# Transformer layer with spatial gating, stick-breaking attention and a convolutional gated feed-forward

A Trainium2 kernel in Tile, and a series of changes to it. Each change is traced through the code, then its result is given.

The kernel runs one layer over 2176 token columns (128 sample, 2048 prompt). The first phase projects six pieces into queries, keys, values and gate rows with split high and low F32R products on TensorE, and stores them to DRAM scratch cut along the token axis. The second phase runs prompt and sample attention units in a software pipeline: `weigh` takes sigmoids on ScalarE and reverse running products on VectorE, and a `gating` generator fills in between. Later phases mix the branches and run the feed-forward. Pools with tagged slots hold the tiles, tracked tile dependencies supply the semaphores, and `load` chains each prefetch behind the previous one.

## The inputs

The reference program's inputs, by name, type and shape:

~~~text
x_prompt: float32 [1, 2048, 1024]
x_sample: float32 [8, 16, 1024]
cache_sb_k: float32 [1, 8, 512, 8, 64]
cache_sb_v: float32 [1, 8, 512, 8, 64]
cache_ffn_conv: float32 [1, 8, 2, 5632]
w_in: float32 [1, 1024, 2560]
g_pre_mix: float32 [1, 1024]
ln_v_g: float32 [1, 512]
ln_v_b: float32 [1, 512]
w_spatial: float32 [1, 4, 128, 128]
b_spatial: float32 [1, 4, 128]
g_out_a: float32 [1, 512]
g_out_b: float32 [1, 512]
w_out: float32 [1, 1024, 1024]
g_post_mix: float32 [1, 1024]
g_pre_ffn: float32 [1, 1024]
w_up: float32 [1, 1024, 5632]
conv_w: float32 [1, 3, 5632]
conv_b: float32 [1, 5632]
w_down: float32 [1, 2816, 1024]
g_post_ffn: float32 [1, 1024]
~~~

## The kernel

This version passes the check below. Parts that the changes do not touch are left out, as marked.

~~~python
from contextlib import ExitStack
import concourse.bass as bass
import concourse.tile as tile
from concourse import mybir
from concourse._compat import with_exitstack
F32 = mybir.dt.float32
F32R = mybir.dt.float32r
AF = mybir.ActivationFunctionType
ALU = mybir.AluOpType
PSUM = bass.MemoryType.PSUM
DRAM = bass.MemoryType.DRAM
P = 128
D = 1024
KD = D // P
SEQ = 2048
NSAMP = 128
NB, NS = 8, 16
TOK = SEQ + NSAMP
NTT = TOK // P
SGW = 512
HEADS, HD = 8, 64
PAST = 512
DFF = 2816
NF = DFF // P
EPS = 1e-6
PIECES = [(0, 384), (384, 384), (768, 384), (1152, 384), (1536, 384), (1920, 256)]
FBLK = [(0, 362, 364), (722, 364, 364), (1448, 364, 364)]
PAIRS = [0, 4, 1, 5, 2, 6, 3, 7]
FGROUPS = [5, 5, 4, 4, 4]
NPART = 2
TAIL = 470
C_GPM, C_GOM, C_GPF, C_GOF = 0, 8, 16, 24
C_GA, C_GB = 32, 36
C_CW = 40
C_CB = C_CW + 3 * 2 * NF
C_N = C_CB + 2 * NF
@with_exitstack
def hybrid_kernel(ctx: ExitStack, tc: tile.TileContext, a: dict):
    nc = tc.nc
    dma = nc.sync.dma_start
    loaded = []
    def load(out, in_):
        with ExitStack() as c:
            if loaded:
                c.enter_context(tc.issue_after(loaded[-1]))
            loaded.append(dma(out, in_).ins)
    cpool = ctx.enter_context(tc.tile_pool(name="const", bufs=1, reuse_waits="tile"))
    dpool = ctx.enter_context(tc.tile_pool(name="dram", bufs=1, space=DRAM))
    ident = cpool.tile([P, P], F32, name="ident")
    ones = cpool.tile([P, P], F32, name="ones")
    mhalf = cpool.tile([P, 8], F32, name="mhalf")
    cvec = cpool.tile([P, C_N], F32, name="cvec")
# ... lines 53 to 55 left out
    onesr = cpool.tile([P, P], F32R, name="onesr")
    nc.vector.tensor_copy(onesr, ones)
    masks = cpool.tile([P, NS], F32, name="masks")
    warm = cpool.tile([P, 1], F32, name="warm")
    nc.scalar.activation(warm, mhalf[:, 0:1], AF.Gelu_apprx_tanh)
    qs = cpool.tile([P, 2, 4, NSAMP], F32R, name="qs")
    ks = cpool.tile([P, 2, 4, NSAMP], F32R, name="ks")
    rall = cpool.tile([P, NTT], F32, name="rall")
    class Scratch:
        def __init__(self, name, shape, axis, cuts, dt=F32):
            self.axis, self.cuts, self.t = axis, cuts, []
            for i, (c0, c1) in enumerate(zip(cuts, cuts[1:])):
                sh = list(shape)
                sh[axis] = c1 - c0
                self.t.append(dpool.tile(sh, dt, name=f"{name}{i}").bitcast(F32))
        def parts(self, c0, c1):
            out = []
            for t, b0, b1 in zip(self.t, self.cuts, self.cuts[1:]):
                lo, hi = max(b0, c0), min(b1, c1)
                if lo < hi:
                    ix = [slice(None)] * self.axis + [slice(lo - b0, hi - b0)]
                    out.append((t[tuple(ix)], lo - c0, hi - c0))
            return out
    LATE = [0, PIECES[-1][0], TOK]
    q_s = [Scratch(f"q_s{f}_", [2, P, TOK], 2, LATE, F32R) for f in range(4)]
    k_s = [Scratch(f"k_s{f}_", [2, P, TOK], 2, LATE, F32R) for f in range(4)]
    v_s = Scratch("v_s", [TOK, 512], 0, LATE)
    va_s = Scratch("va_s", [TOK, 512], 0, LATE)
    na_s = Scratch("na_s", [2, 4, P, TOK], 3, [p[0] for p in PIECES] + [TOK], F32R)
    ob_s = Scratch("ob_s", [4, P, TOK], 2, [0, NSAMP] + [NSAMP + c * 512 for c in range(1, 5)])
    x1_s = Scratch("x1_s", [KD, P, TOK], 2, [0, 768, 1536, TOK])
    wpools = []
    chains = []
    def tick():
        for g in list(chains):
            if next(g, StopIteration) is StopIteration:
                chains.remove(g)
    def finish():
        while chains:
            tick()
    def store(out, in_, then=None, wait=1):
        def chain():
            for _ in range(wait):
                yield
            stores.append(dma(out, in_).ins)
            if then is not None:
                stored.add(then)
        chains.append(chain())
# ... lines 104 to 118 left out
    def split(pool, src, shape, tag, bufs=None):
        hi = pool.tile(shape, F32R, tag=tag + "hi", name=tag + "hi", bufs=bufs)
        lo = pool.tile(shape, F32R, tag=tag + "lo", name=tag + "lo", bufs=bufs)
        nc.scalar.copy(hi, src)
        nc.vector.tensor_tensor(out=lo, in0=src, in1=hi.bitcast(F32), op=ALU.subtract)
        return hi, lo
    def weights(src, keep=None, out=None):
        wpool = wpools[-1]
        n = src.shape[1]
        wr = wpool.tile([P, KD, P], F32, tag="wr", name="wr", bufs=2)[:, :n]
        if out is None:
            pool, tag, bufs = (*keep, 1) if keep else (wpool, "w", 3)
            out = [pool.tile([P, KD, P], F32R, tag=tag + t, name="w" + t, bufs=bufs)[:, :n] for t in ("hi", "lo")]
        hi, lo = out
        load(wr, src)
        nc.scalar.copy(hi, wr)
        nc.vector.tensor_tensor(out=lo, in0=wr, in1=hi.bitcast(F32), op=ALU.subtract)
        return hi, lo
    def sq_sum(pool, key, acc, src, first, n):
        sq = pool.tile([P, 4, 384 if key != "b" else 182], F32, tag="sq" + key, name="sq", bufs=1)
        nc.scalar.activation(sq[:, :, :n], src, AF.Square)
        nc.vector.tensor_add(sq[:, 0:2, :n], sq[:, 0:2, :n], sq[:, 2:4, :n])
        if first:
            nc.vector.tensor_add(acc[:, :n], sq[:, 0, :n], sq[:, 1, :n])
        else:
            nc.vector.tensor_add(sq[:, 0, :n], sq[:, 0, :n], sq[:, 1, :n])
            nc.vector.tensor_add(acc[:, :n], acc[:, :n], sq[:, 0, :n])
    def rstd_chain(pool, pspool, key, acc, n, width, shared=None, w=None):
# ... lines 147 to 150 left out
        out = pspool.tile([P, 512], F32, tag="st" + key, name="rb", bufs=1)
# ... lines 152 to 154 left out
        var = pool.tile([P, 4], F32, tag="var" + key, name="var", bufs=2)
# ... lines 156 to 158 left out
        r = pool.tile([P, 4], F32, tag="rstd" + key, name="rstd", bufs=2)
# ... lines 160 to 166 left out
        dg = pool.tile([P, 2, w], F32R, tag=tag, name="dg", bufs=1) if w else pool.tile(
# ... lines 168 to 183 left out
    def norm_chain(pool, pspool, key, src, nk, n, width):
        acc = pool.tile([P, 182], F32, tag="sqa" + key, name="sqa", bufs=1)
        for k0 in range(0, nk, 4):
            sq_sum(pool, key, acc, src[:, k0:k0 + 4, :n], k0 == 0, n)
            yield
        yield
        return (yield from rstd_chain(pool, pspool, key, acc, n, width, w=182))[1]
    def sq_step(pool, key, acc, src, first, n, eng=None):
        if first:
            nc.scalar.activation(acc[:, :n], src, AF.Square)
        else:
            sq = pool.tile([P, TAIL if key == "y" else 384], F32, tag="sq1" + key, name="sq1", bufs=2)
            nc.scalar.activation(sq[:, :n], src, AF.Square)
            (eng or nc.gpsimd).tensor_tensor(out=acc[:, :n], in0=acc[:, :n], in1=sq[:, :n], op=ALU.add)
    held = set()
    def lock(key):
        while key in held:
            yield
        held.add(key)
    def mm3(ps, whi, wlo, ahi, alo, start, stop):
        nc.tensor.matmul(ps, lhsT=whi, rhs=ahi, start=start, stop=False)
        nc.tensor.matmul(ps, lhsT=whi, rhs=alo, start=False, stop=False)
        nc.tensor.matmul(ps, lhsT=wlo, rhs=ahi, start=False, stop=stop)
    kqs = ExitStack()
    kq, first = [], {}
    def open_kq():
        kq.append(kqs.enter_context(tc.tile_pool(name="p2k", bufs=1, reuse_waits="tile", side="right")))
    def load_keys(t, h, part):
        src, o0, o1 = k_s[h // 2].parts(NSAMP, TOK)[part]
        for hl in range(2):
            load(t.bitcast(F32)[hl * 64:hl * 64 + 64, o0:o1], src[hl, (h % 2) * 64:(h % 2 + 1) * 64])
    def key_tile(h):
        slot = 2 if h == HEADS - 1 else h % 3
        return kq[slot // 2].tile([P, SEQ], F32R, tag=f"K{slot}", name="K2", bufs=1)
    def load_queries(h, pr):
        t = kq[0].tile([P, 2, 256], F32R, tag="Q", name="Q", bufs=5)
        for src, o0, o1 in q_s[h // 2].parts(NSAMP + pr * 256, NSAMP + (pr + 1) * 256):
            for hl in range(2):
                rows = slice(hl * 64, hl * 64 + 64)
                load(t.bitcast(F32)[rows, :, o0:o1],
                    src[:, (h % 2) * 64:(h % 2 + 1) * 64].rearrange("j p n -> p j n"))
        return t
    with ExitStack() as c1:
        one = c1.enter_context(tc.tile_pool(name="p1c", bufs=1, reuse_waits="tile"))
        two = c1.enter_context(tc.tile_pool(name="p1b", bufs=2, reuse_waits="tile"))
        gat = c1.enter_context(tc.tile_pool(name="p1g", bufs=2, reuse_waits="tile"))
        prep = ExitStack()
        pre = prep.enter_context(tc.tile_pool(name="p1x", bufs=3, reuse_waits="tile", side="right"))
        wpools.append(c1.enter_context(tc.tile_pool(name="w1", bufs=2, reuse_waits="tile")))
        late = c1.enter_context(tc.tile_pool(name="p1l", bufs=2, reuse_waits="tile"))
        ps1 = c1.enter_context(tc.tile_pool(name="p1ps", bufs=6, space=PSUM, reuse_waits="tile"))
        ps1s = c1.enter_context(tc.tile_pool(name="p1st", bufs=1, space=PSUM, reuse_waits="tile"))
        def prep_chain(pc, H):
            c0, n = pc
            hhi = late.tile([P, KD, 384], F32R, tag="hhi", name="hhi")
            hlo = late.tile([P, KD, 384], F32R, tag="hlo", name="hlo")
            H += [hhi, hlo]
            acc = pre.tile([P, 384], F32, tag="sqap", name="sqp", bufs=1)
            for k0 in range(0, KD, 4):
                x = pre.tile([P, 4, 384], F32, tag="x", name="x")
                for k in range(0, 4, 2):
                    load(x[:, k:k + 2, :n], a["xT"][:, k0 + k:k0 + k + 2, c0:c0 + n])
                for j in range(4):
                    k = k0 + j
                    g = cvec[:, C_GPM + k:C_GPM + k + 1]
                    nc.scalar.activation(hhi[:, k, :n], x[:, j, :n], AF.Copy, scale=g)
                    nc.vector.scalar_tensor_tensor(out=hlo[:, k, :n], in0=x[:, j, :n], scalar=g,
                                                   in1=hhi[:, k, :n].bitcast(F32), op0=ALU.mult, op1=ALU.subtract)
                    if j == 1:
                        yield
# ... lines 254 to 256 left out
            rb = late.tile([P, 384], F32, tag="rb", name="rb")
# ... lines 258 to 260 left out
        lng = one.tile([P, 2, 512], F32, name="lng")
        def load_consts():
            yield
            dma(lng, a["ln"])
            yield
            dma(masks, a["masks"])
        def piece_jobs(pi, H, Hn):
# ... lines 268 to 270 left out
            def when_ready(fn):
                def chain():
                    while len(H) < 4:
                        yield
                    fn()
                if len(H) < 4:
                    chains.append(chain())
                else:
                    fn()
            def feature(fw, evac):
                def run(w):
                    whi, wlo = w
                    ps = ps1.tile([P, 512], F32, tag="ps", name="psf")[:, :n]
                    for k in range(KD):
                        mm3(ps, whi[:, k], wlo[:, k], H[0][:, k, :n], H[1][:, k, :n], k == 0, k == KD - 1)
                        if k == 3:
                            tick()
                    evac(ps)
                return (lambda: weights(a["win_f"][fw])), run
            def token(which, evac):
                pss = []
                def fetch(k):
                    wk = gat.tile([P, 512], F32, tag="wk", name="wk", bufs=3)
                    load(wk, a["win_t"][which, k])
                    return split(gat, wk, [P, 512], "wk", bufs=3)
                def run(k, w):
                    whi, wlo = w
                    if k == 0:
                        pss.extend(ps1.tile([P, 512], F32, tag="ps", name="pst") for _ in range(ntile))
                    for i in range(ntile):
                        hi, lo = H[0][:, k, i * P:(i + 1) * P], H[1][:, k, i * P:(i + 1) * P]
                        nc.tensor.matmul(pss[i], lhsT=hi, rhs=whi, start=(k == 0), stop=False)
                        nc.tensor.matmul(pss[i], lhsT=hi, rhs=wlo, start=False, stop=False)
                        nc.tensor.matmul(pss[i], lhsT=lo, rhs=whi, start=False, stop=(k == KD - 1))
                    if k == KD - 1:
                        for i in range(ntile):
                            evac(i, pss[i])
                return [(lambda k=k: fetch(k), lambda w, k=k: run(k, w)) for k in range(KD)]
            def evac_va(i, ps):
                vt = gat.tile([P, 512], F32, tag="va", name="va", bufs=4)
                nc.scalar.activation(vt, ps, AF.Gelu_apprx_tanh, scale=H[2][:, i:i + 1])
                r0 = c0 + i * P
                def chain():
                    for _ in range(i):
                        yield
                    bst = two.tile([P, 6], F32, tag="bst", name="bst")
                    nc.vector.bn_stats(out=bst, in_=vt)
                    bag = two.tile([P, 2], F32, tag="bag", name="bag")
                    nc.vector.bn_aggr(out=bag, in_=bst)
                    ve = two.tile([P, 1], F32, tag="ve", name="ve")
                    nc.vector.tensor_scalar(out=ve, in0=bag[:, 1:2], scalar1=EPS, scalar2=None, op0=ALU.add)
                    rs = two.tile([P, 1], F32, tag="rs", name="rs")
                    nc.gpsimd.tensor_tensor(out=rs, in0=ve, in1=mhalf[:, 0:1], op=ALU.pow)
                    yield
                    nc.vector.tensor_scalar(out=vt, in0=vt, scalar1=bag[:, 0:1], scalar2=rs[:, 0:1],
                                            op0=ALU.subtract, op1=ALU.mult)
                    nc.vector.tensor_tensor(out=vt, in0=vt, in1=lng[:, 0], op=ALU.mult)
                    yield
                    nc.vector.tensor_tensor(out=vt, in0=vt, in1=lng[:, 1], op=ALU.add)
                    if r0 == 0:
                        dma(a["o_sgv"], vt)
                    store(va_s.parts(r0, r0 + P)[0][0], vt)
                chains.append(chain())
            def evac_v(i, ps):
                r0 = c0 + i * P
                vt = gat.tile([P, 512], F32, tag="vt", name="vt")
                nc.scalar.activation(vt, ps, AF.Copy, scale=H[2][:, i:i + 1])
                store(a["o_v"][r0:r0 + P], vt)
                store(v_s.parts(r0, r0 + P)[0][0], vt)
            def evac_qk(ft, ps):
                isq, f = ft < 4, ft % 4
                tf = late.tile([P, 384], F32, tag="tf", name="tf")
                thl = late.tile([P, 2, 384], F32R, tag="thl", name="thl", bufs=3)[:, :, :n]
                if isq:
                    nc.vector.scalar_tensor_tensor(out=tf[:, :n], in0=ps, scalar=HD ** -0.5, in1=H[3][:, :n],
                                                   op0=ALU.mult, op1=ALU.mult)
                else:
                    nc.vector.tensor_tensor(out=tf[:, :n], in0=ps, in1=H[3][:, :n], op=ALU.mult)
                    store(a["o_kT"][f * P:(f + 1) * P, c0:c0 + n], tf[:, :n])
                nc.scalar.copy(thl[:, 0], tf[:, :n])
                nc.vector.tensor_tensor(out=thl[:, 1], in0=tf[:, :n], in1=thl[:, 0].bitcast(F32), op=ALU.subtract)
                store((q_s if isq else k_s)[f].parts(c0, c0 + n)[0][0].rearrange("h p n -> p h n"),
                      thl.bitcast(F32), (ft, pi))
                if c0 == 0:
                    nc.vector.tensor_copy((qs if isq else ks)[:, :, f], thl[:, :, :NSAMP].bitcast(F32))
                if ft == 4 and Hn is not None:
                    chains.append(prep_chain(PIECES[pi + 1], Hn))
            jobs += token(1, lambda i, ps: when_ready(lambda: evac_va(i, ps)))
            jobs += token(0, lambda i, ps: when_ready(lambda: evac_v(i, ps)))
            for ft in (4, 5, 6, 7, 0, 1, 2, 3):
                jobs.append(feature(ft, lambda ps, ft=ft: evac_qk(ft, ps)))
            return jobs
        jobs = []
        H = H0 = []
        for pi in range(len(PIECES)):
            Hn = [] if pi + 1 < len(PIECES) else None
            jobs += piece_jobs(pi, H, Hn)
            if Hn is not None:
                H = Hn
        def early():
            while len(H) < 4:
                yield
            prep.close()
# ... lines 374 to 399 left out
    with ExitStack() as c2:
        fil = c2.enter_context(tc.tile_pool(name="p2f", bufs=1, reuse_waits="tile"))
        c2.push(kqs)
        two = c2.enter_context(tc.tile_pool(name="p2b", bufs=2, reuse_waits="tile"))
        kq.append(two)
        psz = c2.enter_context(tc.tile_pool(name="p2z", bufs=3, space=PSUM, reuse_waits="tile"))
        pst = c2.enter_context(tc.tile_pool(name="p2t", bufs=2, space=PSUM, reuse_waits="tile"))
        pso = c2.enter_context(tc.tile_pool(name="p2o", bufs=1, space=PSUM, reuse_waits="tile"))
        psf = c2.enter_context(tc.tile_pool(name="p2g", bufs=2, space=PSUM, reuse_waits="tile"))
        def weigh(W, step, fill, hide, carry):
            s = two.tile([P, 1024], F32, tag="s", name="s", bufs=4)
            S = two.tile([P, 1032], F32, tag="S", name="S", bufs=3)
            for c0 in range(0, W, step):
                cn = min(step, W - c0)
                z = psz.tile([P, 512], F32, tag="z", name="z")[:, :cn]
                fill(z, c0, cn)
                nc.scalar.activation(s[:, c0:c0 + cn], z, AF.Sigmoid)
                if hide and c0 + cn == W:
                    hide(s)
                nc.gpsimd.tensor_scalar(out=S[:, c0:c0 + cn], in0=s[:, c0:c0 + cn], scalar1=-1.0, scalar2=1.0,
                                        op0=ALU.mult, op1=ALU.add)
            if carry is None:
                nc.gpsimd.memset(S[:, W:W + 1], 1.0)
            else:
                nc.gpsimd.tensor_copy(S[:, W:W + 1], carry)
            R = S[:, 0:W][:, ::-1]
            nc.vector.tensor_tensor_scan(out=R, data0=R, data1=R, initial=1.0 if carry is None else carry,
                                         op0=ALU.mult, op1=ALU.bypass)
            nc.vector.tensor_tensor(out=s[:, :W], in0=s[:, :W], in1=S[:, 1:W + 1], op=ALU.mult)
            return s, S
        loaded.append(stores[-1])
        units = []
        obs = fil.tile([P, 4, NSAMP], F32, name="obs")
        def sample_unit(b):
            W = PAST + NS
            H = W // 2
            st = {}
            def pre():
                qb = [fil.tile([P, KD * P], F32R, tag=t, name="qb", bufs=2)[:, :640] for t in ("xh", "xl")]
                for hl in range(2):
                    nc.gpsimd.memset(qb[hl].bitcast(F32), 0.0)
                    for g in range(2):
                        rows = slice(g * 64, g * 64 + 64)
# ... lines 443 to 445 left out
                vnew = fil.tile([P, 512], F32, tag="va", name="vnew", bufs=2)[:NS]
                load(vnew, v_s.parts(b * NS, (b + 1) * NS)[0][0])
                vc = fil.tile([P, 4, 512], F32, tag="ub", name="vc", bufs=2)
                k = []
                for c in range(2):
                    k0, k1 = c * H, min((c + 1) * H, PAST)
                    n = k1 - k0
                    kr = fil.tile([P, 4 * H], F32, tag="xr", name="kr").rearrange("p (k n) -> p k n", k=4)[:, :, :n]
                    load(kr, a["ckT"][b][:, :, k0:k1])
                    hi, lo = (fil.tile([P, 4 * H], F32R, tag=f"fw{2 * c + i}", name=f"ck{i}").rearrange(
# ... lines 456 to 465 left out
            def weights_():
                qb, k = st["k"]
                def fill(z, c0, cn):
                    hi, lo = k[c0 // H]
                    for kt in range(4):
                        q0, q1 = (q[:, kt * P:(kt + 1) * P] for q in qb)
                        mm3(z, q0, q1, hi[:, kt], lo[:, kt], kt == 0, kt == 3)
                def hide(s):
                    nc.gpsimd.tensor_tensor(out=s[:, PAST:W], in0=s[:, PAST:W], in1=masks, op=ALU.mult)
                st["w"] = weigh(W, H, fill, hide, None)[0]
            def transposes():
                w = st["w"]
                wT = st["wT"] = fil.tile([P, 8 * P], F32, tag="nhl", name="wTs").rearrange("p (j c) -> p j c", c=P)
                pt = pst.tile([P, 4, P], F32, tag="pt", name="pt")
                for j in range(4):
                    nc.tensor.transpose(pt[:, j], w[:, j * P:(j + 1) * P], ident)
                nc.scalar.copy(wT[:, :4], pt)
                pt = pst.tile([P, 4, P], F32, tag="pt", name="pt")
                nc.tensor.transpose(pt[:NS, 0], w[:, PAST:W], ident)
                nc.scalar.copy(wT[:NS, 4], pt[:NS, 0])
            def values(part):
# ... lines 487 to 490 left out
                po = pso.tile([P, 256], F32, tag="po", name="pos")[:, :P]
# ... lines 492 to 497 left out
                o = fil.tile([P, 512], F32, tag="o", name="os", bufs=2)[:, :P]
                nc.scalar.copy(o, po)
                pt = pst.tile([P, 4, P], F32, tag="pt", name="pt")
# ... lines 501 to 507 left out
            return pre, weights_, transposes, values
        def sections(pr):
            n = 2 * pr + 2
            if n <= 8:
                return [(0, n)]
            left = 4 if n <= 12 else 8
            return [(left, n), (0, left)]
        def prompt_unit(hp, pr, sec, i, g, shared):
# ... lines 516 to 519 left out
            W = P * n
# ... lines 521 to 523 left out
            def pre():
                if ("K", g) not in shared:
                    shared["K", g] = key_tile(h)
                    for part in range(2):
                        load_keys(shared["K", g], h, part)
                if ("Q", g, pr) not in shared:
                    shared["Q", g, pr] = load_queries(h, pr)
            def weights_():
                if "V" not in shared and pr == PAIRS[1]:
                    shared["V"] = two.tile([P, 16, P], F32, tag="V", name="V", bufs=1)
                    for src, o0, o1 in v_s.parts(NSAMP, TOK):
                        load(shared["V"][:, o0 // P:o1 // P],
                             src[:, hp * P:(hp + 1) * P].rearrange("(j p) c -> p j c", p=P))
                K2, Q = shared["K", g], shared["Q", g, pr]
                def fill(z, c0, cn):
                    for j in range(2):
                        nc.tensor.matmul(z, lhsT=Q[:, j, i * P:(i + 1) * P], rhs=K2[:, b0 * P + c0:b0 * P + c0 + cn],
                                         start=(j == 0), stop=(j == 1))
                def hide(s):
                    nc.gpsimd.affine_select(out=s[:, W - P:W], in_=s[:, W - P:W], pattern=[[-1, P]],
                                            compare_op=ALU.is_gt, fill=0.0, base=0, channel_multiplier=1)
                st["w"], S = weigh(W, 512, fill, hide if own else None, None if own else shared["left", t, g])
                if b0:
                    shared["left", t, g] = two.tile([P, 1], F32, tag="left", name="left", bufs=8)
                    nc.vector.tensor_copy(shared["left", t, g], S[:, 0:1])
            def transposes():
                for j0 in range(b0, b0 + n, 4):
                    jn = min(4, b0 + n - j0)
                    if ("T", pr, j0, g) not in shared:
                        shared["T", pr, j0, g] = two.tile([P, 4, 2 * P], F32, tag="wT", name="wT", bufs=6)
                    pt = pst.tile([P, 4, P], F32, tag="pt", name="pt")
                    for j in range(jn):
                        nc.tensor.transpose(pt[:, j], st["w"][:, (j0 - b0 + j) * P:(j0 - b0 + j + 1) * P], ident)
                    nc.scalar.copy(shared["T", pr, j0, g][:, :jn, i * P:(i + 1) * P], pt[:, :jn])
            def values(part):
                if g == 0 or i == 0:
                    return
                cut = [b0 + n * p // NPART for p in range(NPART + 1)]
                if part == 0 and own:
                    shared["po", pr] = pso.tile([P, 2 * P], F32, tag="po", name="po")
                po = shared["po", pr]
                for j in range(cut[part], cut[part + 1]):
# ... lines 566 to 568 left out
                    for gg in range(2):
                        T = shared["T", pr, b0 + (j - b0) // 4 * 4, gg]
# ... lines 571 to 574 left out
                if ("ob", c) not in shared:
                    shared["ob", c] = two.tile([P, 512], F32, tag="ob", name="ob")
                    shared["n", c] = 0
                ob = shared["ob", c]
                nc.vector.tensor_copy(ob[:, (pr % 2) * 256:(pr % 2 + 1) * 256], po)
                shared["n", c] += 1
                if shared["n", c] == 2:
                    dma(ob_s.parts(cs.start, cs.stop)[0][0][hp], ob)
            return pre, weights_, transposes, values, W
        wst = fil.tile([P, 2, 4, P], F32, name="wst")
        bst = fil.tile([P, 2, 4], F32, name="bst")
        ga = fil.tile([P, 512], F32, name="ga")
        def load_gating():
            dma(bst, a["bst"])
            dma(ga, a["ga"])
            nc.gpsimd.memset(wst, 0.0)
            dma(wst[:, 1], a["wst"])
            for b in range(NB):
                dma(wst[b * NS:(b + 1) * NS, 0, :, b * NS:(b + 1) * NS], a["wst"][0:NS, :, 0:NS])
            for i in range(2):
                nc.gpsimd.affine_select(out=wst[:, i], in_=wst[:, i], pattern=[[0, 4], [1, P]],
                                        compare_op=ALU.is_ge, fill=0.0, base=0, channel_multiplier=-1)
        def gate_chain(i, u):
            kind = 0 if i == 0 else 1
            vt = fil.tile([P, 512], F32, tag="va", name="va", bufs=2)
            load(vt, va_s.parts(i * P, (i + 1) * P)[0][0])
            yield
            pm = psf.tile([P, 4, P], F32, tag="pf", name="pm")
            for h in range(4):
                nc.tensor.matmul(pm[:, h], lhsT=wst[:, kind, h], rhs=vt[:, h * P:(h + 1) * P], start=True, stop=True)
            o = fil.tile([P, 512], F32, tag="o", name="o", bufs=2)
# ... lines 606 to 609 left out
            six = two.tile([P, 6], F32, tag="six", name="six")
            nc.vector.bn_stats(out=six, in_=o)
            mv = two.tile([P, 2], F32, tag="mv", name="mv")
            nc.vector.bn_aggr(out=mv, in_=six)
            ms = two.tile([P, 1], F32, tag="ms", name="ms")
# ... lines 615 to 617 left out
            rs = two.tile([P, 1], F32, tag="rs", name="rs")
# ... lines 619 to 622 left out
            pt = psf.tile([P, 4, P], F32, tag="pf", name="pn")
            for h in range(4):
                nc.tensor.transpose(pt[:, h], o[:, h * P:(h + 1) * P], ident)
            nhl = fil.tile([P, 2, 4, P], F32R, tag="nhl", name="nhl")
            nc.scalar.copy(nhl[:, 0], pt)
            nc.vector.tensor_tensor(out=nhl[:, 1], in0=pt, in1=nhl[:, 0].bitcast(F32), op=ALU.subtract)
            dst = na_s.parts(i * P, (i + 1) * P)[0][0]
            for hl in range(2):
                store(dst[hl].rearrange("f p n -> p f n"), nhl[:, hl].bitcast(F32))
        def gating():
            load_gating()
            uw = []
            for k in range(KD):
                wr = fil.tile([P, 1056], F32, tag="xr", name="ur")[:, :512]
                load(wr, a["win_u"][k])
                w = fil.tile([P, 2, 528], F32R, tag=f"fw{k}", name="uw")[:, :, :512]
                g = cvec[:, C_GPM + k:C_GPM + k + 1]
                nc.scalar.activation(w[:, 0], wr, AF.Copy, scale=g)
                nc.vector.scalar_tensor_tensor(out=w[:, 1], in0=wr, scalar=g, in1=w[:, 0].bitcast(F32),
                                               op0=ALU.mult, op1=ALU.subtract)
                uw.append(w)
                yield
            def fetch(i):
                xr = fil.tile([P, 1056], F32, tag="xr", name="xr")[:, :KD * P].rearrange("p (k n) -> p k n", n=P)
                load(xr, a["xT"][:, :, i * P:(i + 1) * P])
                hi, lo = (fil.tile([P, KD * P], F32R, tag=t, name=t, bufs=2).rearrange("p (k n) -> p k n", n=P)
                          for t in ("xh", "xl"))
                nc.scalar.copy(hi, xr)
                nc.vector.tensor_tensor(out=lo, in0=xr, in1=hi.bitcast(F32), op=ALU.subtract)
                return hi, lo
            x = fetch(0)
            n = 0
            for i in range(NTT):
                if n == 0:
                    n = m = 4 if i < 8 else 3
                    ub = fil.tile([P, 4, 512], F32, tag="ub", name="ub", bufs=2)
                nxt = fetch(i + 1) if i + 1 < NTT else None
                ps = psf.tile([P, 512], F32, tag="pf", name="pu")
                for k in range(KD):
                    hi, lo, w = x[0][:, k], x[1][:, k], uw[k]
                    nc.tensor.matmul(ps, lhsT=hi, rhs=w[:, 0], start=(k == 0), stop=False)
                    nc.tensor.matmul(ps, lhsT=hi, rhs=w[:, 1], start=False, stop=False)
                    nc.tensor.matmul(ps, lhsT=lo, rhs=w[:, 0], start=False, stop=(k == KD - 1))
                    if k % 2:
                        yield
                nc.scalar.activation(ub[:, m - n], ps, AF.Copy, scale=rall[:, i:i + 1])
                n -= 1
                if n == 0:
                    nc.scalar.activation(ub[:, :m], ub[:, :m], AF.Gelu_apprx_tanh)
                    def rest(i=i, m=m, ub=ub):
                        for j in range(m):
                            yield from gate_chain(i - m + 1 + j, ub[:, j])
                    chains.append(rest())
                x = nxt
        NSTEP = KD + NTT * 4
        for hp in range(4):
            shared = first if hp == 0 else {}
            for b, pr in enumerate(PAIRS):
                for sec in range(len(sections(pr))):
                    for i in range(2):
                        for g in range(2):
                            units.append(prompt_unit(hp, pr, sec, i, g, shared))
                if hp == 0:
                    units.append(sample_unit(b) + (0,))
                    begin = len(units)
        PRE, LAG = 6, 3
        stages = [(0, -PRE, ()), (1, 0, ())]
        stages += [(3, LAG + 1 + part, (part,)) for part in reversed(range(NPART))]
        stages += [(2, LAG, ())]
        begin += LAG + 1 + NPART
        total = sum(u[4] for u in units[begin:-6])
        fill_, done, steps = gating(), 0, 0
        for i in range(-PRE, len(units) + LAG + 1 + NPART):
            for stage, lag, args in stages:
                if 0 <= i - lag < len(units):
                    units[i - lag][stage](*args)
            if begin <= i < len(units):
                done += units[i][4]
                while steps * total < NSTEP * done and fill_:
                    if next(fill_, StopIteration) is StopIteration:
# ... lines 703 to 708 left out
    wpools.append(ctx.enter_context(tc.tile_pool(name="w3", bufs=2, reuse_waits="tile", side="right")))
    hpool = ctx.enter_context(tc.tile_pool(name="h2", bufs=1, reuse_waits="tile", side="right"))
    def ffn_prep_chain(pool, pspool, fb, out, free):
        s0, n0, n1 = FBLK[fb]
        subs = [(o, min(182, n0 + n1 - o)) for o in range(0, n0 + n1, 182)]
        rbs = pool.tile([P, 728], F32, tag="rbs", name="rbs", bufs=1)
        def fetch_x1(off, n):
            x = pool.tile([P, KD, 182], F32, tag="xp", name="xp")
            for src, o0, o1 in x1_s.parts(s0 + off, s0 + off + n):
                dma(x[:, :, o0:o1], src.rearrange("k p n -> p k n"))
            return x
# ... lines 720 to 729 left out
        hhi = hpool.tile([P, KD, 728], F32R, tag="hhi", name="hhi")
        hlo = hpool.tile([P, KD, 728], F32R, tag="hlo", name="hlo")
# ... lines 732 to 744 left out
    ypool = ctx.enter_context(tc.tile_pool(name="y", bufs=1, reuse_waits="tile", side="right"))
    h2 = []
    with ExitStack() as c3:
        ains = [c3.enter_context(tc.tile_pool(name=f"p3a{i}", bufs=1, reuse_waits="tile")) for i in range(2)]
        two = c3.enter_context(tc.tile_pool(name="p3b", bufs=2, reuse_waits="tile"))
        ps3 = c3.enter_context(tc.tile_pool(name="p3ps", bufs=5, space=PSUM, reuse_waits="tile"))
        ps3s = c3.enter_context(tc.tile_pool(name="p3st", bufs=1, space=PSUM, reuse_waits="tile"))
        def mix_prep_chain(pi, A):
            c0, n = PIECES[pi]
            ain = ains[pi % 2]
            ahi = ain.tile([P, KD, 384], F32R, tag="ahi", name="ahi")
            alo = ain.tile([P, KD, 384], F32R, tag="alo", name="alo")
            A += [ahi, alo]
            ob = []
            for f0, f1, pool in ((0, 3, ains[0]), (3, 4, two)):
                t = pool.tile([P, f1 - f0, 384], F32, tag="obr", name="ob", bufs=1)
# ... lines 761 to 766 left out
            acc = two.tile([P, 384], F32, tag="suma", name="suma", bufs=1)
# ... lines 768 to 779 left out
        def x1_chain(pi, mix, acc):
            c0, n = PIECES[pi]
            yield from lock("x")
            def fetch(k):
                t = two.tile([P, 2, 384], F32, tag="x", name="x", bufs=3)
                (load if k < 6 else dma)(t[:, :, :n], a["xT"][:, k:k + 2, c0:c0 + n])
                x.append(t)
# ... lines 787 to 791 left out
            if pi < 2:
                sumb = two.tile([P, 384], F32, tag="dgb", name="sumb", bufs=1)
# ... lines 794 to 809 left out
        def h2_chain(pi, mix, acc):
# ... lines 811 to 816 left out
            for k in range(KD):
                t = two.tile([P, 384], F32, tag="h", name="h")
# ... lines 819 to 827 left out
        def mix_jobs(pi, A, An):
            c0, n = PIECES[pi]
            st = {}
            def run(m, w):
                whi, wlo = w
                if m == 0:
                    st["mix"] = two.tile([P, KD, 384], F32, tag="mix", name="mix")
                    st["sum"] = two.tile([P, 384], F32, tag="sumx", name="sumx")
# ... lines 836 to 838 left out
                ps = ps3.tile([P, 512], F32, tag="ps", name="psm")
# ... lines 840 to 849 left out
        def wout(m):
            if m not in KEEP:
                return weights(a["wout"][m])
            if m not in resident:
                resident[m] = weights(a["wout"][m], (two if m else ains[0], f"k{m}"))
            return resident[m]
        KEEP = (0, 2)
        h2 += [hpool.tile([P, KD, 728], F32R, tag=t, name=t) for t in ("hhi", "hlo")]
        for t in h2:
            nc.gpsimd.memset(t.bitcast(F32)[:, :, NSAMP:NSAMP + 2], 0.0)
        A = []
# ... lines 861 to 863 left out
        for pi in range(len(PIECES)):
            An = [] if pi + 1 < len(PIECES) else None
            jobs += mix_jobs(pi, A, An)
            A = An
        ready = drive(jobs, more=[lambda f=f: weights(a["wup"][f]) for f in (0, NF)])
        finish()
    with ExitStack() as c4:
        two = c4.enter_context(tc.tile_pool(name="p4b", bufs=2, reuse_waits="tile"))
        one = c4.enter_context(tc.tile_pool(name="p4c", bufs=1, reuse_waits="tile"))
        psu = c4.enter_context(tc.tile_pool(name="p4u", bufs=2, space=PSUM, reuse_waits="tile"))
        psd = c4.enter_context(tc.tile_pool(name="p4d", bufs=2, space=PSUM, reuse_waits="tile"))
        hist = one.tile([P, 2 * NF, NB, 2], F32, name="hist")
        dma(hist, a["hist"])
        nhs = one.tile([P, 2 * NF, NB, 2], F32, name="nhs")
        nhp = one.tile([P, 2 * NF, 2], F32, name="nhp")
        C0 = 150
        NT = 726
        def block_jobs(fb, h2, h2n):
# ... lines 882 to 884 left out
            def up(f, w):
# ... lines 886 to 889 left out
                ps = psu.tile([P, 1024], F32, tag="pu", name="pu")
# ... lines 891 to 896 left out
                if f == 2 * NF - 1:
                    st["up"] = True
                    if h2n is None:
                        x = st["x"] = hpool.tile([P, KD, 728], F32R, tag="hhi", name="xl").bitcast(F32)
# ... lines 901 to 905 left out
                y = (ypool if first and f == 0 else two).tile([P, NT], F32, tag="yg" if f < NF else "yv", name="y")
                nc.scalar.activation(y, ps[:, C0:C0 + NT], AF.Identity, scale=w2, bias=cb)
                def tap(o, i, w):
                    nc.vector.scalar_tensor_tensor(out=o, in0=i, scalar=w, in1=o, op0=ALU.mult, op1=ALU.add)
# ... lines 910 to 928 left out
            def up_job(f):
                return (lambda: weights(a["wup"][f])), (lambda w: up(f, w))
            def down(f0, G, m, parts, w):
                dhi, dlo = w
                if f0 == 0 and m == 0:
                    st["acc"] = one.tile([P, KD, NT], F32, tag="acc", name="acc")
                acc = st["acc"]
                last = f0 + G == NF
                CS = [slice(0, 362), slice(362, NT)]
                if last and h2n is None:
                    CS = [slice(0, TAIL), slice(TAIL, NT)]
                cs = [CS[pi] for pi in parts]
                pds = [psd.tile([P, 512], F32, tag="pd", name="pd") for _ in cs]
# ... lines 942 to 947 left out
                for pi, pd, c in zip(parts, pds, cs):
# ... lines 949 to 954 left out
                    if last:
                        if m == 0:
                            st["sum", pi] = one.tile([P, TAIL], F32, tag=f"sumy{pi}", name="sumy")
# ... lines 958 to 960 left out
            def down_job(f0, G, m):
                return (lambda: weights(a["wdown"][m][:, f0:f0 + G])), (lambda w: down(f0, G, m, (0, 1), w))
            def last_job(f0, G, m, pi):
                def fetch():
                    if pi == 0:
                        if m == 0:
                            st["keep"] = hpool.tile([P, KD, 728], F32R, tag="hlo", name="wl").rearrange(
# ... lines 968 to 992 left out
            def y_chain(acc, c, pi, ssum):
# ... lines 994 to 1000 left out
                for k in range(KD):
                    o = acc[:, k, c]
                    xr = two.tile([P, 364], F32, tag="xr", name="xr", bufs=4)
# ... lines 1004 to 1016 left out
            def hook(job, fn):
                def run(w):
                    fn()
                    job[1](w)
                return job[0], run
# ... lines 1022 to 1057 left out
def _layout(inputs):
    import numpy as np
    i = {k: np.asarray(v) for k, v in inputs.items()}
    f32 = np.float32
    def cols(v):
        return v.reshape(-1, P).T
    def tiles(w):
        k, m = w.shape
        return w.reshape(k // P, P, m // P, P).transpose(2, 1, 0, 3)
    o = {}
    x = np.concatenate([i["x_sample"].reshape(NSAMP, D), i["x_prompt"].reshape(SEQ, D)], 0)
    o["xT"] = x.T.reshape(KD, P, TOK).transpose(1, 0, 2)
    w = i["w_in"][0]
    o["win_f"] = tiles(w[:, 1024:2048])
    o["win_u"] = w[:, 0:512].reshape(KD, P, 512)
    o["win_t"] = np.stack([w[:, 2048:2560], w[:, 512:1024]]).reshape(2, KD, P, 512)
    o["wout"] = tiles(i["w_out"][0])
    o["wup"] = tiles(i["w_up"][0])
    o["wdown"] = tiles(i["w_down"][0])
    o["cvec"] = np.concatenate(
        [cols(i[n][0]) for n in ("g_pre_mix", "g_post_mix", "g_pre_ffn", "g_post_ffn", "g_out_a", "g_out_b")]
        + [cols(i["conv_w"][0].reshape(-1)), cols(i["conv_b"][0])], 1)
    o["ln"] = np.broadcast_to(np.stack([i["ln_v_g"][0], i["ln_v_b"][0]]), (P, 2, 512))
    bs = i["b_spatial"][0]
    o["bst"] = np.stack([np.tile(bs[:, :NS], (1, NB)), bs]).transpose(2, 0, 1)
    o["ga"] = np.broadcast_to(i["g_out_a"][0], (P, 512))
    o["wst"] = i["w_spatial"][0].transpose(2, 0, 1)
    o["ckT"] = i["cache_sb_k"][0].transpose(0, 2, 3, 1).reshape(NB, 4, P, PAST).transpose(0, 2, 1, 3)
    o["cv"] = i["cache_sb_v"][0].reshape(NB, 4, P, 512).transpose(0, 2, 1, 3)
    o["hist"] = i["cache_ffn_conv"][0].transpose(2, 0, 1).reshape(2 * NF, P, NB, 2).transpose(1, 0, 2, 3)
    o["ident"] = np.eye(P, dtype=f32)
    q, k = np.arange(P)[:, None], np.arange(NS)[None, :]
    o["masks"] = (k < q % NS).astype(f32)
    return {k: np.ascontiguousarray(v) for k, v in o.items()}
_OUTS = {"o_yT": (KD, P, TOK), "o_kT": (512, TOK), "o_v": (TOK, 512), "o_sgv": (NSAMP, 512),
         "o_cs": (P, 2 * NF, NB, 2), "o_cp": (P, 2 * NF, 2)}
def kernel(**inputs):
    import numpy as np
    import concourse.bacc as _bacc
    from concourse.bass_utils import run_bass_kernel_spmd as _run
    nc = _bacc.Bacc("TRN2", target_bir_lowering=False, num_devices=1)
    arrays = _layout(inputs)
    aps = {n: nc.dram_tensor(n, v.shape, mybir.dt.from_np(v.dtype), kind="ExternalInput").ap()
           for n, v in arrays.items()}
    for n, s in _OUTS.items():
        aps[n] = nc.dram_tensor(n, s, F32, kind="ExternalOutput").ap()
# ... lines 1104 to 1117 left out
~~~

## The check

Each version is built for the chip and then run in the instruction-level simulator with its race detector on. The run must end, and the outputs must be finite and agree with the reference within bounds. A version can fail by a data race (a PSUM bank conflict among them), a semaphore race, a deadlock, NaN or inf, wrong values, a read of memory that it has not written, or a refusal by the build. The simulator fills memory that was never written with NaN and refuses most reads of bytes that still belong to an earlier tile. Tile gives a tile its slot at its first write; tiles of one tag take their slots in the order in which the code first writes them, while other ready work may be reordered; a deadlock over slots is found when the kernel is built.

## Change 1, to the kernel above

~~~diff
--- before.py
+++ after.py
@@ -76,7 +76,7 @@
                     ix = [slice(None)] * self.axis + [slice(lo - b0, hi - b0)]
                     out.append((t[tuple(ix)], lo - c0, hi - c0))
             return out
-    LATE = [0, PIECES[-1][0], TOK]
+    LATE = [0, PIECES[-2][0], TOK]
     q_s = [Scratch(f"q_s{f}_", [2, P, TOK], 2, LATE, F32R) for f in range(4)]
     k_s = [Scratch(f"k_s{f}_", [2, P, TOK], 2, LATE, F32R) for f in range(4)]
     v_s = Scratch("v_s", [TOK, 512], 0, LATE)
@@ -239,6 +239,7 @@
             hlo = late.tile([P, KD, 384], F32R, tag="hlo", name="hlo")
             H += [hhi, hlo]
             acc = pre.tile([P, 384], F32, tag="sqap", name="sqp", bufs=1)
+            xs = []
             for k0 in range(0, KD, 4):
                 x = pre.tile([P, 4, 384], F32, tag="x", name="x")
                 for k in range(0, 4, 2):
@@ -358,7 +359,7 @@
             jobs += token(1, lambda i, ps: when_ready(lambda: evac_va(i, ps)))
             jobs += token(0, lambda i, ps: when_ready(lambda: evac_v(i, ps)))
             for ft in (4, 5, 6, 7, 0, 1, 2, 3):
-                jobs.append(feature(ft, lambda ps, ft=ft: evac_qk(ft, ps)))
+                jobs.append(feature(4 + ft, lambda ps, ft=ft: evac_qk(ft, ps)))
             return jobs
         jobs = []
         H = H0 = []
@@ -585,8 +586,20 @@
         bst = fil.tile([P, 2, 4], F32, name="bst")
         ga = fil.tile([P, 512], F32, name="ga")
         def load_gating():
-            dma(bst, a["bst"])
-            dma(ga, a["ga"])
+            bsp = fil.tile([P, 8, P], F32, tag="ub", name="bsp", bufs=2)
+            dma(bsp, a["bsp"].rearrange("p i h t -> p (i h) t"))
+            for j in range(8):
+                nc.vector.tensor_tensor(out=bsp[:, j], in0=bsp[:, j], in1=ident, op=ALU.mult)
+            nc.vector.tensor_reduce(out=bst.rearrange("p i h -> p (i h)"), in_=bsp, axis=mybir.AxisListType.X,
+                                    op=ALU.add)
+            dg = fil.tile([P, 512], F32, tag="o", name="dga", bufs=2)
+            pg = psf.tile([P, 512], F32, tag="pf", name="pg")
+            for f in range(4):
+                fs = slice(f * P, (f + 1) * P)
+                nc.vector.tensor_scalar(out=dg[:, fs], in0=ident, scalar1=cvec[:, C_GA + f:C_GA + f + 1],
+                                        scalar2=None, op0=ALU.mult)
+                nc.tensor.matmul(pg[:, fs], lhsT=ones, rhs=dg[:, fs], start=True, stop=True)
+            nc.scalar.copy(ga, pg)
             nc.gpsimd.memset(wst, 0.0)
             dma(wst[:, 1], a["wst"])
             for b in range(NB):
@@ -634,7 +647,7 @@
             uw = []
             for k in range(KD):
                 wr = fil.tile([P, 1056], F32, tag="xr", name="ur")[:, :512]
-                load(wr, a["win_u"][k])
+                load(wr.rearrange("p (f m) -> p f m", f=4), a["win_f"][0:4, :, k].rearrange("f p m -> p f m"))
                 w = fil.tile([P, 2, 528], F32R, tag=f"fw{k}", name="uw")[:, :, :512]
                 g = cvec[:, C_GPM + k:C_GPM + k + 1]
                 nc.scalar.activation(w[:, 0], wr, AF.Copy, scale=g)
@@ -1068,8 +1081,7 @@
     x = np.concatenate([i["x_sample"].reshape(NSAMP, D), i["x_prompt"].reshape(SEQ, D)], 0)
     o["xT"] = x.T.reshape(KD, P, TOK).transpose(1, 0, 2)
     w = i["w_in"][0]
-    o["win_f"] = tiles(w[:, 1024:2048])
-    o["win_u"] = w[:, 0:512].reshape(KD, P, 512)
+    o["win_f"] = tiles(np.concatenate([w[:, 0:512], w[:, 1024:2048]], 1))
     o["win_t"] = np.stack([w[:, 2048:2560], w[:, 512:1024]]).reshape(2, KD, P, 512)
     o["wout"] = tiles(i["w_out"][0])
     o["wup"] = tiles(i["w_up"][0])
@@ -1079,8 +1091,7 @@
         + [cols(i["conv_w"][0].reshape(-1)), cols(i["conv_b"][0])], 1)
     o["ln"] = np.broadcast_to(np.stack([i["ln_v_g"][0], i["ln_v_b"][0]]), (P, 2, 512))
     bs = i["b_spatial"][0]
-    o["bst"] = np.stack([np.tile(bs[:, :NS], (1, NB)), bs]).transpose(2, 0, 1)
-    o["ga"] = np.broadcast_to(i["g_out_a"][0], (P, 512))
+    o["bsp"] = np.broadcast_to(np.stack([np.tile(bs[:, :NS], (1, NB)), bs]), (P, 2, 4, P))
     o["wst"] = i["w_spatial"][0].transpose(2, 0, 1)
     o["ckT"] = i["cache_sb_k"][0].transpose(0, 2, 3, 1).reshape(NB, 4, P, PAST).transpose(0, 2, 1, 3)
     o["cv"] = i["cache_sb_v"][0].reshape(NB, 4, P, 512).transpose(0, 2, 1, 3)
~~~

The change moves the `LATE` cut to the start of the second-last piece, packs the `u` weights into `win_f`, and builds `bst` and `ga` on chip in `load_gating`. Two things are to be checked: whether every access to `q_s`, `k_s`, `v_s` and `va_s` covers its full range across the new cut, and whether `load_gating` gives `bst` and `ga` the former host values in slots free to take.

`PIECES[-2][0]` is 1536, the end of piece 3 and 12 × 128. Every store to these four through `parts(...)[0][0]` names one piece or 128 rows of one, so it stays in one part. `load_keys` takes columns 128–1535 to `0:1408` and 1536–2175 to `1408:2048`. The queries of `pr` 5, columns 1408–1663, straddle the cut, and `load_queries` loops over both parts. `V` divides at block 11 of 16. Every range is covered.

The product of `bsp` with `ident` keeps only `t = p`, so the reduction leaves `bst[p, i, h]`. `ones` against diagonals of `cvec` columns 32–35 puts `g_out_a` into every row of `pg`. The Trainium skill ("PSUM — Partial Sum Buffer") states that a starting matmul clears bits, not data, so the four column groups survive. `feature(4 + ft, ...)` reaches columns 1024 on, and tiles 0–3 hold the `u` columns.

The last sample unit's last stage is traced five steps after its index and `gating` starts seven after. The `vc` and `os` readers therefore precede `bsp` and `dga`.

Verdict: it passes the check.

Result: the version passed the check.

## Change 2, on top of change 1

~~~diff
--- before.py
+++ after.py
@@ -76,7 +76,7 @@
                     ix = [slice(None)] * self.axis + [slice(lo - b0, hi - b0)]
                     out.append((t[tuple(ix)], lo - c0, hi - c0))
             return out
-    LATE = [0, PIECES[-2][0], TOK]
+    LATE = [0, PIECES[-1][0], TOK]
     q_s = [Scratch(f"q_s{f}_", [2, P, TOK], 2, LATE, F32R) for f in range(4)]
     k_s = [Scratch(f"k_s{f}_", [2, P, TOK], 2, LATE, F32R) for f in range(4)]
     v_s = Scratch("v_s", [TOK, 512], 0, LATE)
@@ -239,7 +239,6 @@
             hlo = late.tile([P, KD, 384], F32R, tag="hlo", name="hlo")
             H += [hhi, hlo]
             acc = pre.tile([P, 384], F32, tag="sqap", name="sqp", bufs=1)
-            xs = []
             for k0 in range(0, KD, 4):
                 x = pre.tile([P, 4, 384], F32, tag="x", name="x")
                 for k in range(0, 4, 2):
@@ -359,7 +358,7 @@
             jobs += token(1, lambda i, ps: when_ready(lambda: evac_va(i, ps)))
             jobs += token(0, lambda i, ps: when_ready(lambda: evac_v(i, ps)))
             for ft in (4, 5, 6, 7, 0, 1, 2, 3):
-                jobs.append(feature(4 + ft, lambda ps, ft=ft: evac_qk(ft, ps)))
+                jobs.append(feature(ft, lambda ps, ft=ft: evac_qk(ft, ps)))
             return jobs
         jobs = []
         H = H0 = []
@@ -647,7 +646,7 @@
             uw = []
             for k in range(KD):
                 wr = fil.tile([P, 1056], F32, tag="xr", name="ur")[:, :512]
-                load(wr.rearrange("p (f m) -> p f m", f=4), a["win_f"][0:4, :, k].rearrange("f p m -> p f m"))
+                load(wr, a["win_u"][k])
                 w = fil.tile([P, 2, 528], F32R, tag=f"fw{k}", name="uw")[:, :, :512]
                 g = cvec[:, C_GPM + k:C_GPM + k + 1]
                 nc.scalar.activation(w[:, 0], wr, AF.Copy, scale=g)
@@ -1081,7 +1080,8 @@
     x = np.concatenate([i["x_sample"].reshape(NSAMP, D), i["x_prompt"].reshape(SEQ, D)], 0)
     o["xT"] = x.T.reshape(KD, P, TOK).transpose(1, 0, 2)
     w = i["w_in"][0]
-    o["win_f"] = tiles(np.concatenate([w[:, 0:512], w[:, 1024:2048]], 1))
+    o["win_f"] = tiles(w[:, 1024:2048])
+    o["win_u"] = w[:, 0:512].reshape(KD, P, 512)
     o["win_t"] = np.stack([w[:, 2048:2560], w[:, 512:1024]]).reshape(2, KD, P, 512)
     o["wout"] = tiles(i["w_out"][0])
     o["wup"] = tiles(i["w_up"][0])
~~~

The change restores the old `LATE` cut and the separate `win_u` array with its indexing, removes `xs`, and keeps the on-chip construction of `bst` and `ga`. Two things are to be checked: whether `feature(ft, ...)` and `a["win_u"][k]` address the columns that `_layout` now packs, and whether the `ub`, `o` and `pf` tiles of `load_gating` get their slots and yield the right `bst` and `ga`.

`tiles(w[:, 1024:2048])` makes eight tiles, tile `ft` starting at column 1024 + 128·`ft`. The loop passes 0 to 7 both to `feature(ft, ...)` and to `evac_qk`, which treats 0–3 as queries and 4–7 as keys. `win_u` is `w[:, 0:512]` reshaped to `(KD, P, 512)`, so `a["win_u"][k]` is the `[P, 512]` block that `wr` takes. Indices and packing agree. The cut at 1920 is where the last piece starts, so single-part stores stay whole.

`bsp` is 4 KiB per partition in a `ub` slot sized for `[P, 4, 512]`, `dga` is a 2 KiB `o` tile, and `pg` is one bank of `pf`. The last sample unit's last stage comes at its index + 5 and `gating` begins at that index + 7, so the `ub` and `o` readers of the samples are traced earlier. `bsp` is read only on VectorE, `dga` only by four matmuls, and `pg` only by `nc.scalar.copy(ga, pg)`; none waits on a later tile. The `ident` mask leaves the bias at `t = p`, and the `ones` product repeats `g_out_a` in each row.

Verdict: it passes the check.

Result: the version passed the check.

## Change 3, on top of change 1

~~~diff
--- before.py
+++ after.py
@@ -76,7 +76,7 @@
                     ix = [slice(None)] * self.axis + [slice(lo - b0, hi - b0)]
                     out.append((t[tuple(ix)], lo - c0, hi - c0))
             return out
-    LATE = [0, PIECES[-2][0], TOK]
+    LATE = [0, PIECES[-1][0], TOK]
     q_s = [Scratch(f"q_s{f}_", [2, P, TOK], 2, LATE, F32R) for f in range(4)]
     k_s = [Scratch(f"k_s{f}_", [2, P, TOK], 2, LATE, F32R) for f in range(4)]
     v_s = Scratch("v_s", [TOK, 512], 0, LATE)
@@ -239,7 +239,6 @@
             hlo = late.tile([P, KD, 384], F32R, tag="hlo", name="hlo")
             H += [hhi, hlo]
             acc = pre.tile([P, 384], F32, tag="sqap", name="sqp", bufs=1)
-            xs = []
             for k0 in range(0, KD, 4):
                 x = pre.tile([P, 4, 384], F32, tag="x", name="x")
                 for k in range(0, 4, 2):
~~~

The change returns the `LATE` cut to the start of the last piece and removes the empty list `xs` from `prep_chain`. Two things are to be checked: whether each `parts(...)[0][0]` store in `evac_va`, `evac_v` and `evac_qk` lies wholly within one part of the scratch, and whether `load_keys` and `load_queries` read every column they need across the cut, after it is stored.

`LATE` becomes `[0, 1920, 2176]`. Pieces 0 to 4 cover columns 0–1919 and piece 5 covers 1920–2175. `evac_qk` stores `c0` to `c0 + n` of one piece; `evac_va` and `evac_v` store 128 rows of one, and 1920 is 15 × 128. No store straddles the cut, so `parts(...)[0][0]` is the whole range each time.

`load_keys` finds columns 128–1919 in part 0 for `0:1792` and 1920–2175 in part 1 for `1792:2048`; `pre` asks for both. Query ranges start at 128 + 256·`pr`, and `pr` 7 starts at 1920 exactly, so each of the eight lies in one part.

Each part is its own `dpool` tile, so a load after a store is a tracked dependency on that tile. It becomes a wait on the store's completion semaphore, the ordering that the Trainium skill ("DMA: Bandwidth & Descriptors") requires between two DMAs. `loaded.append(stores[-1])` also puts the units' loads behind the last issued store. `xs` was only created, so its removal takes nothing away.

Verdict: it passes the check.

Result: the version passed the check.

## Change 4, to the kernel above

~~~diff
--- before.py
+++ after.py
@@ -634,7 +634,7 @@
             uw = []
             for k in range(KD):
                 wr = fil.tile([P, 1056], F32, tag="xr", name="ur")[:, :512]
-                load(wr, a["win_u"][k])
+                load(wr.rearrange("p (f m) -> p f m", f=4), a["win_f"][0:4, :, k].rearrange("f p m -> p f m"))
                 w = fil.tile([P, 2, 528], F32R, tag=f"fw{k}", name="uw")[:, :, :512]
                 g = cvec[:, C_GPM + k:C_GPM + k + 1]
                 nc.scalar.activation(w[:, 0], wr, AF.Copy, scale=g)
~~~

The change makes `gating` load each `wr` tile from the first four feature tiles of `win_f` instead of from `win_u`. Two things are to be checked: whether the rearranged source and the `p f m` view of `wr` agree in shape and element order, and whether `win_f[0:4]`, as `_layout` packs it, holds the same columns of `w` as `win_u`.

`a["win_f"][0:4, :, k]` is four tiles of 128 rows by 128 columns, and "f p m -> p f m" makes it `[128, 4, 128]`. `wr` has 512 columns viewed as 4 × 128. The shapes agree, and `wr[p, 128f + m]` receives element `m` of tile `f` at row `p` of block `k`. The load is well formed, and nothing in it can be refused or race.

`_layout` packs `o["win_f"] = tiles(w[:, 1024:2048])`, so tiles 0–3 are columns 1024–1535 of `w`. These are the tiles that `feature(ft, ...)` uses for `ft` 0–3, where `isq` holds: the query weights. `o["win_u"]` is `w[:, 0:512]`, and no tile of `win_f` contains those columns.

Every `uw` tile therefore holds query weights times the gain. For all 17 token tiles `ps` is a query projection, `ub` is its Gelu, and `gate_chain` receives that as `u` and stores `nhl` into `na_s`. Keys, values and gate rows come from first-phase loads and stay right. The gated branch, and what is mixed from it, is finite but wrong.

Verdict: it gives wrong values.

Result: the version gave wrong values.

~~~text
output 0 (1, 2048, 1024): relative error 7.155e-01 (under 2e-2 is asked for); farthest at (0, 1002, 707): 1.9470300674438477 for -4.792398452758789
output 1 (8, 16, 1024): relative error 7.068e-01 (under 2e-2 is asked for); farthest at (3, 4, 23): 0.8618861436843872 for -4.93721866607666
output 2 (1, 1, 2048, 8, 64): relative error 4.386e-07 (under 2e-2 is asked for); farthest at (0, 0, 846, 2, 46): 2.272369384765625 for 2.272364854812622
output 3 (1, 1, 2048, 8, 64): relative error 4.386e-07 (under 2e-2 is asked for); farthest at (0, 0, 186, 6, 58): 2.829772710800171 for 2.8297688961029053
output 4 (1, 8, 16, 8, 64): relative error 4.382e-07 (under 2e-2 is asked for); farthest at (0, 6, 4, 1, 58): -1.9722260236740112 for -1.972222924232483
[cut]
~~~

## Change 5, to the kernel above

~~~diff
--- before.py
+++ after.py
@@ -421,7 +421,7 @@
             if carry is None:
                 nc.gpsimd.memset(S[:, W:W + 1], 1.0)
             else:
-                nc.gpsimd.tensor_copy(S[:, W:W + 1], carry)
+                nc.vector.tensor_copy(S[:, W:W + 1], carry)
             R = S[:, 0:W][:, ::-1]
             nc.vector.tensor_tensor_scan(out=R, data0=R, data1=R, initial=1.0 if carry is None else carry,
                                          op0=ALU.mult, op1=ALU.bypass)
~~~

The change moves the copy of `carry` into `S[:, W:W + 1]` from the GpSimd engine to the vector engine. Two things are to be checked: whether that column holds `carry` before the final product reads `S[:, 1:W + 1]` on the same engine, and whether the copy can take its place among the writes to the `S` slot and reads of `left` without a circular wait.

The `nc.gpsimd.tensor_scalar` calls fill columns 0 to `W` − 1 of `S`, and the scan works in place on `S[:, 0:W]`. Column `W` is written by the copy alone; `W` is at most 1024 and the tile is 1032 wide. The product reads `S[:, 1:W + 1]`, so copy and product form a read-after-write on one tile. The Trainium skill ("VectorE: DVE Perf Modes") states that the pipeline drain does not make such a read safe and a semaphore does; dependency tracking supplies that wait. Column `W` holds `carry` when the product reads it.

`carry` is a `left` tile filled by a right section traced earlier. One `pr` makes four of them against `bufs=8`. `S` has three slots, so a call's tile may have to wait until the tile of an earlier call frees its slot. The readers of that tile are its own scan, its product and its `left` copy, all traced earlier, and they need their own sigmoids and GpSimd steps, an older `left` and, for the copy, a `left` slot that reads traced earlier release. Every wait of the moved copy points backward, so the strict-FIFO VectorE queue closes no circle.

Verdict: it passes the check.

Result: the version passed the check.
